# A change to a kernel

A Trainium2 kernel in Tile. Each change is traced through the code before it is run; then its result is given, and at the end why.

## The inputs

From the reference program:

~~~python
D_MODEL = 1024
BATCH = 1
SEQ = 256
DEPTH = 1
D_FF = 2816
A_HEADS = 8
A_HEAD_DIM = 64
A_WIDTH = A_HEADS * A_HEAD_DIM
MOBA_BLOCK = 256
MOBA_TOPK = 3
Q_CHUNK = 64
G_GROUPS = 8
G_CHUNK = 128
G_WIDTH = 512
G_GROUP_DIM = G_WIDTH // G_GROUPS
IN_WIDTH = 3 * A_WIDTH + 2 * G_WIDTH
N_BRANCHES = 2
EPS = 1e-6
kernel_name = "hybrid_moba_gmlp_macaron_block"
_drawn_inputs = setup_inputs
def setup_inputs(seed: int = 0) -> dict:
    key = jax.random.key(seed)
    ks = jax.random.split(key, 24)
    L, D = DEPTH, D_MODEL
    def w(k, shape, fan_in, mult=1.0):
        return jax.random.normal(k, shape, jnp.float32) * (mult * fan_in ** -0.5)
    def gain(k, shape):
        return 1.0 + 0.05 * jax.random.normal(k, shape, jnp.float32)
    def bias(k, shape, s=0.02):
        return s * jax.random.normal(k, shape, jnp.float32)
    return {
        "x": jax.random.normal(ks[0], (BATCH, SEQ, D), jnp.float32),
        "ffn1_norm": gain(ks[1], (L, D)),
        "ffn1_w_gate": w(ks[2], (L, D, D_FF), D),
        "ffn1_w_up": w(ks[3], (L, D, D_FF), D),
        "ffn1_w_down": w(ks[4], (L, D_FF, D), D_FF),
        "mix_norm": gain(ks[5], (L, D)),
        "w_in": w(ks[6], (L, D, IN_WIDTH), D),
        "gmlp_ln_g": gain(ks[7], (L, G_WIDTH)),
        "gmlp_ln_b": bias(ks[8], (L, G_WIDTH)),
        "gmlp_w_s": w(ks[9], (L, G_GROUPS, G_CHUNK, G_CHUNK), G_CHUNK, 0.5),
        "gmlp_b_s": 1.0 + bias(ks[10], (L, G_GROUPS, G_CHUNK), 0.05),
        "w_branch_attn": w(ks[11], (L, A_WIDTH, D), A_WIDTH),
        "w_branch_gmlp": w(ks[12], (L, G_WIDTH, D), G_WIDTH),
        "w_gate": w(ks[13], (L, D, N_BRANCHES * D), D),
        "b_gate": bias(ks[14], (L, N_BRANCHES * D)),
        "w_out": w(ks[15], (L, D, D), D),
        "ffn2_norm": gain(ks[16], (L, D)),
        "ffn2_w_gate": w(ks[17], (L, D, D_FF), D),
        "ffn2_w_up": w(ks[18], (L, D, D_FF), D),
        "ffn2_w_down": w(ks[19], (L, D_FF, D), D_FF),
        "final_norm": gain(ks[20], (D,)),
    }
def setup_inputs(seed=0):
    import zlib
    import numpy as np
    out = dict(_drawn_inputs(seed))
    spreads = {}
    factors = {'gmlp_ln_g': 8.0,
     'gmlp_ln_b': 34.678,
     'gmlp_b_s': 3.592,
     'b_gate': 8.0,
     'ffn2_norm': 3.061}
    for name, (base, spread) in spreads.items():
        noise = np.random.default_rng([zlib.crc32(name.encode()), seed]).standard_normal(out[name].shape)
        drawn = base * np.exp(spread * noise) if base else spread * noise
        out[name] = __import__('jax').numpy.asarray(drawn.astype(out[name].dtype))
    for name, factor in factors.items():
        out[name] = (out[name] * factor).astype(out[name].dtype)
    return out
~~~

## The kernel

This version passes the check below. Parts that the changes do not touch are left out, as marked.

~~~python
from contextlib import ExitStack
import numpy as np
import concourse.bass as bass
import concourse.tile as tile
from concourse import mybir
from concourse._compat import with_exitstack
from concourse.masks import make_identity
F32 = mybir.dt.float32
F32R = mybir.dt.float32r
BF16 = mybir.dt.bfloat16
AF = mybir.ActivationFunctionType
ALU = mybir.AluOpType
AX = mybir.AxisListType
PSUM = bass.MemoryType.PSUM
P = 128
D = 1024
S = 256
NT = S // P
DFF = 2816
KB = D // P
FB = DFF // P
HEADS = 8
HD = 64
AW = HEADS * HD
GG = 8
GW = 512
EPS = 1e-6
UC = 256
CH = 256
NC = DFF // CH
FIRST = 2
RING = 5
RAW = 7
DEEP = RING - 1
ALONE = RING - 2
PAIRED = RING - 3
SEVEN = (0, 2, 4, 6)
REST = [k for k in range(FB) if k // 2 not in SEVEN]
PLAIN = len(REST) // 2
WARM = 17
@with_exitstack
def block_kernel(ctx, tc, t, out):
    nc = tc.nc
    consts = ctx.enter_context(tc.tile_pool(name="consts", bufs=1))
    rawp = ctx.enter_context(tc.tile_pool(name="rawp", bufs=RAW))
    sump = ctx.enter_context(tc.tile_pool(name="sump", bufs=2))
    wp = ctx.enter_context(tc.tile_pool(name="wp", bufs=RING))
    act = ctx.enter_context(tc.tile_pool(name="act", bufs=1))
    tmp = ctx.enter_context(tc.tile_pool(name="tmp", bufs=2))
    small = ctx.enter_context(tc.tile_pool(name="small", bufs=4))
    psum = ctx.enter_context(tc.tile_pool(name="psum", bufs=8, space=PSUM))
    dram = ctx.enter_context(tc.tile_pool(name="dram", bufs=1, space=bass.MemoryType.DRAM))
    def bank(name):
        return psum.tile([P, 512], F32, tag="ps", name=name)
    def by_32(x):
        return x.rearrange("p (q t) -> p q t", t=32)
    def h_block(c):
        return h[:, c // 4, :, c % 4 * 32:(c % 4 + 1) * 32]
    ROW = S + 2 * CH
    front = act.tile([P, 2 * FB * S], F32, tag="aT", name="front")
    def load_front(queue, k, end, c0=0, c1=ROW):
        a, b = KB * (k + c0 > 0) + k * ROW + c0, KB + (end - 1) * ROW + c1
        queue.dma_start(front[:, a:b], t["first"][:, a:b])
    load_front(nc.sync, 0, 1, 0, S + CH)
    load_front(nc.scalar, 0, 1, S + CH, ROW)
    load_front(nc.sync, 1, 2)
    ident = consts.tile([P, P], F32, name="ident")
    make_identity(nc, ident)
    nhalf = consts.tile([P, 1], F32, name="nhalf")
    nc.vector.memset(nhalf, -0.5)
    eps = consts.tile([P, 1], F32, name="eps")
    nc.vector.memset(eps, EPS)
    ones = consts.tile([P, P], F32R, name="ones")
    nc.scalar.activation(ones, ident, AF.Identity, scale=0.0, bias=1.0)
    warm = small.tile([P, 1], F32, tag="warm", name="warm", bufs=1)
    nc.scalar.activation(warm, nhalf, AF.Silu)
    zeros = act.tile([P, S], BF16, tag="ws", name="zeros")
    nc.vector.memset(zeros, 0.0)
    wps = bank("warm")
    for i in range(WARM):
        nc.tensor.matmul(wps[:, :S], zeros[:, :P], zeros, start=True, stop=True)
    units = []
    def add_units(name, n):
        first = len(units)
        units.extend((name, i) for i in range(n))
        return first
    f1 = add_units("f1", 2 * NC)
    f1d = []
    for n in range(PLAIN):
        if n < len(SEVEN):
            f1d.append((len(units), n))
            units.extend([("f1s", n, "single"), ("f1s", n, "sums")])
        f1d.append((len(units), None))
        units.append(("f1d", n))
    mq, mk, mgv = (len(units) + i for i in range(3))
    units.extend((name, i) for i in range(2) for name in ("q", "k", "gv"))
    mu, mv = (add_units(name, 2) for name in ("u", "v"))
    mg = add_units("gate", 8)
    mb = len(units)
    units.extend([("bg", 0), ("ba", 0), ("bg", 1), ("ba", 1)])
    mo = add_units("out", 4)
    f2 = add_units("f2", 2 * NC)
    f2d = []
    for i in range(FB // 2):
        f2d.append(len(units))
        units.extend([("f2d", i, "single"), ("f2d", i, "sums")] if i in SEVEN else [("f2d", i)])
    def kind(i):
        return units[i][2] if len(units[i]) > 2 else None
    parts, raws = {}, {}
    fetched, done_to = [2 * FIRST], [2 * FIRST]
    hold = [None]
    def unit_tile(i):
        a, b = t[units[i][0]].shape[2:]
        shape = {"single": [P, 3, 2, 512], "sums": [P, 4, 2, 512]}.get(kind(i), [P, a, 2, b])
        parts[i] = wp.tile(shape, F32R, tag="w", name=f"w{i}")
    def half(i, hf):
        a = t[units[i][0]].shape[2]
        return slice(hf * a // 2, (hf + 1) * a // 2)
    def fetch_to(n):
        while fetched[0] < min(n, hold[0] or n, 2 * len(units)):
            i, hf = divmod(fetched[0], 2)
            fetched[0] += 1
            if kind(i) == "sums":
                continue
            name, u = units[i][:2]
            _, p, a, b = t[name].shape
            raws[i, hf] = rawp.tile([P, a // 2, b], F32, tag="raw", name=f"raw{i}_{hf}")
            nc.sync.dma_start(raws[i, hf], t[name][u][:, half(i, hf), :])
    def split_half(later=False):
        i, hf = divmod(done_to[0], 2)
        if hf == 0:
            unit_tile(i)
        fetch_to(done_to[0] + RAW)
        done_to[0] += 1
        if kind(i):
            return quarters(i, hf)
        w, sl = parts[i], half(i, hf)
        return split(w[:, sl, 0, :], w[:, sl, 1, :], raws.pop((i, hf)), later)
    def quarters(i, hf):
        w = parts[i]
        if kind(i) == "single":
            r = raws[i, hf].rearrange("p one (n c) -> p (one n) c", c=512)
            r, to = (r, w[:, 1:3]) if hf else (r[:, :1], w[:, :1])
        else:
            if hf == 0:
                (a, b), (c, d) = ([r[:, 0, n:n + 512] for n in (0, 512)] for r in [raws.pop((i - 1, k)) for k in range(2)])
                for k in range(2):
                    raws[i, k] = sump.tile([P, 2, 512], F32, tag="sum", name=f"sum{i}_{k}")
                first, second = raws[i, 0], raws[i, 1]
                nc.vector.tensor_add(first[:, 0], a, b)
                nc.vector.tensor_add(first[:, 1], b, d)
                nc.vector.tensor_add(second[:, 0], first[:, 0], d)
                nc.vector.tensor_add(second[:, 1], second[:, 0], c)
            r, to = raws.pop((i, hf)), w[:, 2 * hf:2 * hf + 2]
        return split(to[:, :, 0, :], to[:, :, 1, :], r)
    def split_to(n):
        while done_to[0] < 2 * min(n, len(units)):
            split_half()
        fetch_to(done_to[0] + RAW)
    def unit(i, ahead=PAIRED):
        split_to(i + 1 + ahead)
        return parts[i]
    def mm_high(ps, st, both, first, last):
        nc.tensor.matmul(ps, st, both.rearrange("p two n -> p (two n)"), start=first, stop=last)
    def mm_low(ps, st, both):
        n = both.shape[-1]
        nc.tensor.matmul(ps[:, n:], st, both[:, 0, :], start=False, stop=False)
    def by_passes(sides, ks=range(KB), K=KB):
        for k in ks:
            if k < K - 1:
                for ps, of in sides:
                    (sh, _), both = of(k)
                    mm_high(ps, sh, both, k == 0, False)
        for k in ks:
            for ps, of in sides:
                (_, sl), both = of(k)
                mm_low(ps, sl, both)
        if K - 1 in ks:
            for ps, of in sides:
                (sh, _), both = of(K - 1)
                mm_high(ps, sh, both, False, True)
    def mm3(ps, st, mv_, first, last):
        (sh, sl), (mh, ml) = st, mv_
        nc.tensor.matmul(ps, sh, mh, start=first, stop=False)
        nc.tensor.matmul(ps, sh, ml, start=False, stop=False)
        nc.tensor.matmul(ps, sl, mh, start=False, stop=last)
    def split(hi, lo, src, later=False):
        nc.scalar.copy(hi, src)
        def rest():
            nc.vector.tensor_sub(lo, src, hi.bitcast(F32))
        return rest if later else rest()
    def alloc_T(name, tags):
        return [act.tile([P, 4, 2, S], F32R, tag=tag, name=f"{name}{c}") for c, tag in enumerate(tags)]
    def both_of(nT, k):
        return nT[k // 4][:, k % 4]
    def block_of(nT, k):
        return both_of(nT, k)[:, 0, :], both_of(nT, k)[:, 1, :]
    def in_order():
        return tc.manual_schedule(engines={mybir.EngineType.DVE, mybir.EngineType.Activation})
    squares = {}
    def square(two, pair, name, tag=None):
        if pair == 0:
            squares[name] = act.tile([P, KB, S], F32, tag=tag, name=f"sq{name}")
        to = squares[name][:, 2 * pair:2 * pair + 2, :]
        if len(two.shape) == 4:
            to = to.rearrange("p b (q t) -> p b q t", t=32)
        nc.scalar.activation(to, two, AF.Square, scale=D ** -0.5)
    def token_sums(name, engine=nc.vector):
        sq = squares[name]
        for n in (4, 2, 1):
            engine.tensor_add(sq[:, :n, :], sq[:, :n, :], sq[:, n:2 * n, :])
    def sum_parts(name):
        sq = squares[name]
        squares[name] = tmp.tile([P, 2, S], F32R, tag="hg", name=f"sqp{name}")
        split(squares[name][:, 0, :], squares[name][:, 1, :], sq[:, 0, :])
    def token_factors(name):
        ps = bank(f"sums{name}")
        nc.tensor.matmul(ps, ones, squares.pop(name).rearrange("p two n -> p (two n)"), start=True, stop=True)
        ms = small.tile([P, NT], F32, tag="ms", name=f"ms{name}")
        for j in range(NT):
            so_far = EPS
            for q in range(2):
                own = tmp.tile([P, P], BF16, tag="own", name=f"own{name}{j}{q}", bufs=1)
                to = ms[:, j:j + 1] if q else small.tile([P, 1], F32, tag="ms1", name=f"ms1{name}{j}")
                nc.vector.tensor_tensor_reduce(own, ps[:, q * S + j * P:q * S + (j + 1) * P], ident, 1.0, so_far,
                                               op0=ALU.mult, op1=ALU.add, accum_out=to)
                so_far = to
        r = small.tile([P, NT], F32, tag="rstd", name=f"rstd{name}")
        nc.gpsimd.tensor_tensor(r, ms, nhalf.to_broadcast([P, NT]), op=ALU.pow)
        return [r[:, j:j + 1] for j in range(NT)]
    HALVES = ((0, 512), (512, 512))
    def high_part(nT, c, gain):
        nc.scalar.activation(by_32(block_of(nT, c)[0]), h_block(c), AF.Identity, scale=gain[:, c:c + 1])
    def low_part(nT, c, gain):
        hi, low = block_of(nT, c)
        nc.vector.scalar_tensor_tensor(by_32(low), h_block(c), gain[:, c:c + 1], by_32(hi).bitcast(F32),
                                       op0=ALU.mult, op1=ALU.subtract)
    def down_features(i0, n_units, both_of_k, scale, gain, nT, name, free, near, behind):
        acc = [bank(f"acc{name}{c}") for c in range(KB)]
        K = 2 * n_units
        def blocks(cs, ks):
            def of(c):
                def at(k):
                    w, sl = parts[i0 + k // 2], slice(c * P, (c + 1) * P)
                    return (w[:, k % 2, 0, sl], w[:, k % 2, 1, sl]), both_of_k(k)
                return at
            by_passes([(acc[c], of(c)) for c in cs], ks, K)
        far = n_units - near
        for i in range(far):
            unit(i0 + i, ALONE if i == far - 1 else PAIRED)
            for cs in ((range(4), range(4, 6), range(6, KB)) if i == 0 else (range(KB),)):
                blocks(cs, (2 * i, 2 * i + 1))
            for then in behind[i:i + 1]:
                then()
        lows = []
        for c in range(KB):
            blocks([c], range(2 * far, K))
            for q in range(2):
                nc.vector.scalar_tensor_tensor(h_block(c), by_32(acc[c][:, q * S:(q + 1) * S]), scale, h_block(c),
                                               op0=ALU.mult, op1=ALU.add)
            high_part(nT, c, gain)
            if c:
                low_part(nT, c - 1, gain)
            if c in (4, KB - 1):
                lows.append(split_half(True))
            if c % 2:
                pair = h[:, c // 4, :, (c - 1) % 4 * 32:(c % 4 + 1) * 32]
                square(pair.rearrange("p q (b t) -> p b q t", t=32), c // 2, name, free)
        low_part(nT, KB - 1, gain)
        for rest in lows:
            rest()
        token_sums(name)
        sum_parts(name)
    def product(banks, name, key, st, w, last):
        first = key not in banks
        if first:
            banks[key] = bank(f"acc{name}" + "_".join(map(str, key)))
        mm3(banks[key], st, w, first, last)
    def seven(name, at, i, tokens_of, acc, shared, ahead=DEEP):
        a, b, d = tokens_of(2 * i, 0), tokens_of(2 * i + 1, 0), tokens_of(2 * i + 1, 1)
        last = i == SEVEN[-1]
        def of(w, n):
            return w[:, n, 0, :], w[:, n, 1, :]
        def form(n):
            return tuple(hidden.forms[i][:, n, two, :] for two in range(2))
        w = unit(at, ahead)
        product(shared, name, (1,), a, of(w, 0), last)
        product(acc, name, (0, 0), b, of(w, 1), False)
        product(acc, name, (0, 512), form(3), of(w, 2), False)
        w = unit(at + 1, ahead)
        product(shared, name, (5,), form(0), of(w, 0), last)
        product(shared, name, (7,), form(1), of(w, 1), last)
        product(shared, name, (6,), form(2), of(w, 2), last)
        product(acc, name, (1, 0), d, of(w, 3), False)
    def settle_seven(name, shared, scale, hh):
        p1, p5, p6, p7 = (shared[n,] for n in (1, 5, 6, 7))
        both = sump.tile([P, 2, 512], F32, tag="sum", name=f"both{name}")
        m, u = both[:, 0], both[:, 1]
        def add(x, by, j, c0):
            to = hh[:, j, c0:c0 + 512]
            nc.vector.scalar_tensor_tensor(to, x, by, to, op0=ALU.mult, op1=ALU.add)
        nc.scalar.copy(u, p1)
        add(p1, scale, 0, 0)
        nc.vector.tensor_add(u, p6, u)
        nc.vector.tensor_add(m, p7, u)
        add(m, scale, 1, 0)
        def rest():
            nc.vector.tensor_add(u, p5, u)
            add(u, -scale, 0, 512)
            nc.vector.tensor_add(m, p5, m)
            add(m, -scale, 1, 512)
        return rest
    def down(at, part_of, scale, hh, name, done, cuts, behind):
        acc, shared = {}, {}
        K = 2 * len(at)
        near = K - 4
        def add(ps, j, c0, n):
            sl = slice(c0, c0 + n)
            nc.vector.scalar_tensor_tensor(hh[:, j, sl], ps, scale, hh[:, j, sl], op0=ALU.mult, op1=ALU.add)
        def tokens_of(k, j):
            return tuple(p[:, j * P:(j + 1) * P] for p in part_of(k))
        def ends(j, c0, k):
            return k == (K - 1 if (c0, 512) in cuts[j] else near - 1)
        for i in range(len(at) - 2):
            if i in SEVEN:
                seven(name, at[i], i, tokens_of, acc, shared)
                if i == SEVEN[-1]:
                    settle_seven(name, shared, scale, hh)()
            else:
                w = unit(at[i], DEEP)
                for kk in range(2):
                    for j in range(NT):
                        for c0, n in HALVES:
                            product(acc, name, (j, c0), tokens_of(2 * i + kk, j),
                                    tuple(w[:, kk, two, c0:c0 + n] for two in range(2)), ends(j, c0, 2 * i + kk))
            for then in behind[i:i + 1]:
                then()
        for j in range(NT):
            for c0, n in HALVES:
                if (c0, n) not in cuts[j]:
                    add(acc[j, c0], j, c0, n)
        for j in range(NT):
            for hf, (c0, n) in enumerate(cuts[j]):
                whole = (c0, n) in HALVES
                ps = acc[j, c0] if whole else bank(f"end{name}{j}{c0}")[:, :n]
                for i in range(len(at) - 2, len(at)):
                    for kk in range(2):
                        k = 2 * i + kk
                        w = unit(at[i])
                        mm3(ps, tokens_of(k, j), tuple(w[:, kk, two, c0:c0 + n] for two in range(2)),
                            not whole and k == near, k == K - 1)
                add(ps, j, c0, n)
                done(hh, j, hf)
    def chunk(i0, nT, name, c, us=range(2), ps=None, apart=1, ahead=ALONE):
        if ps is None:
            ps = [bank(f"{name}_{c}{j}") for j in range(NT)]
        for u in us:
            w = unit(i0 + 2 * c + apart * u, ahead)
            for k in range(4):
                for j in range(NT):
                    st = tuple(p[:, j * P:(j + 1) * P] for p in block_of(nT, 4 * u + k))
                    mm3(ps[j], st, (w[:, k, 0, :], w[:, k, 1, :]), u + k == 0, u == 1 and k == 3)
        return ps
    def from_way(to, way):
        squares32 = way.rearrange("(q r) a n -> r q a n", r=32)
        for a in range(4):
            nc.sync.dma_start(to[32 * a:32 * a + 32], squares32[:, :, a, :])
    def by_token(way):
        return way.rearrange("(j p) a n -> p j (a n)", p=P)
    def settle_in(to, back):
        to = to.rearrange("p k two (q c) -> p two q k c", c=32)
        split(to[:, 0], to[:, 1], back.rearrange("p q (k c) -> p q k c", c=32))
    class Hidden:
        def __init__(self, name):
            self.name = name
            self.aT = act.tile([P, FB, 2, S], F32R, tag="aT", name=f"{name}h")
            self.turned, self.way, self.back, self.forms = {}, {}, {}, {}
        def glu(self, c, ps, rs):
            self.turned[c] = tmp.tile([P, NT, CH], F32, tag="hg", name=f"{self.name}t{c}")
            for j in range(NT):
                sg = tmp.tile([P, CH], F32, tag="s", name=f"{self.name}s{c}{j}")
                nc.scalar.activation(sg, ps[j][:, :CH], AF.Silu, scale=rs[j])
                a = tmp.tile([P, CH], F32, tag="a", name=f"{self.name}a{c}{j}")
                nc.vector.scalar_tensor_tensor(a, ps[j][:, CH:], rs[j], sg, op0=ALU.mult, op1=ALU.mult)
                nc.vector.transpose(self.turned[c][:, j, :], a)
        def blocks(self, p):
            return min(4, FB - 4 * p)
        def leave(self, c):
            p, e = divmod(c, 2)
            n = 32 * self.blocks(p)
            if e == 0:
                self.way[p] = dram.tile([S, 4, n], F32, name=f"{self.name}way{p}")
            nc.sync.dma_start(by_token(self.way[p])[:, :, CH * e:CH * (e + 1)], self.turned.pop(c))
        def arrive(self, p):
            n = 32 * self.blocks(p)
            beside = dict(tag="back", bufs=1) if n == P else dict(tag="hg")
            self.back[p] = tmp.tile([P, S // 32, n], F32, name=f"{self.name}back{p}", **beside)
            from_way(self.back[p], self.way.pop(p))
        def form_behind(self, c, tags):
            p, odd = divmod(c - 4, 2)
            for i in SEVEN if p >= 0 and not odd else ():
                if i // 2 == p:
                    n = SEVEN.index(i)
                    if n % 2 == 0:
                        self.two = act.tile([P, 2, 4, 2, P], F32R, tag=tags[n // 2], name=f"{self.name}forms{n}")
                    self.form(p, i % 2, self.two[:, n % 2])
        def form(self, p, e, to):
            def of(j, k):
                return self.back[p][:, 4 * j:4 * j + 4, 64 * e + 32 * k:64 * e + 32 * (k + 1)]
            f = tmp.tile([P, 4, P], F32, tag="form", name=f"{self.name}form{p}{e}", bufs=1)
            of_f = [f[:, n].rearrange("p (q c) -> p q c", c=32) for n in range(4)]
            nc.vector.tensor_sub(of_f[0], of(1, 1), of(1, 0))
            nc.vector.tensor_sub(of_f[1], of(0, 0), of(1, 0))
            nc.vector.scalar_tensor_tensor(of_f[2], of_f[0], -1.0, of(0, 0), op0=ALU.mult, op1=ALU.subtract)
            nc.vector.tensor_add(of_f[3], of_f[2], of(0, 1))
            split(to[:, :, 0, :], to[:, :, 1, :], f)
            self.forms[2 * p + e] = to
        def settle(self, p):
            settle_in(self.aT[:, 4 * p:4 * p + self.blocks(p)], self.back.pop(p))
        def move(self, c):
            if c:
                self.leave(c - 1)
            if c > 2:
                (self.arrive if c % 2 else self.settle)((c - 3) // 2)
        def rest(self):
            last = NC // 2
            def first():
                self.leave(NC - 1)
                self.arrive(last - 1)
                self.arrive(last)
            return [first, lambda: self.settle(last - 1), lambda: self.settle(last)]
    nT = alloc_T("n1", ("nA", "nB"))
    def inputs_of(rows):
        return rows.rearrange("p (k c) -> p k c", k=KB)[:, :, :S]
    for i in range(FIRST):
        unit_tile(i)
    for k in range(KB):
        if k > 1:
            load_front(nc.sync, k, k + 1)
        row = front[:, KB + k * ROW:KB + (k + 1) * ROW]
        x, w, g = row[:, :S], row[:, S:], front[:, k:k + 1]
        x_hi, x_lo = block_of(nT, k)
        hi, lo = (parts[k // 4][:, k % 4, q, :] for q in range(2))
        def x_high():
            nc.scalar.activation(x_hi, x, AF.Identity, scale=g)
        def x_low():
            nc.vector.scalar_tensor_tensor(x_lo, x, g, x_hi.bitcast(F32), op0=ALU.mult, op1=ALU.subtract)
        with in_order():
            x_high()
            if k == 0:
                nc.vector.tensor_copy(hi[:, :CH], w[:, :CH])
                nc.scalar.copy(hi[:, CH:], w[:, CH:])
            else:
                nc.scalar.copy(hi, w)
            x_low()
            for c in (slice(0, CH), slice(CH, 2 * CH)) if k == 0 else (slice(0, 2 * CH),):
                nc.vector.tensor_sub(lo[:, c], w[:, c], hi[:, c].bitcast(F32))
    fetch_to(2 * FIRST + 6)
    sums = [[bank(f"f1_0{j}") for j in range(NT)]]
    for k in range(KB):
        hi, lo = (parts[k // 4][:, k % 4, q, :] for q in range(2))
        st = [tuple(p[:, j * P:(j + 1) * P] for p in block_of(nT, k)) for j in range(NT)]
        for c in (slice(0, CH), slice(CH, 2 * CH)) if k == 0 else (slice(0, 2 * CH),):
            for j in range(NT):
                nc.tensor.matmul(sums[0][j][:, c], st[j][0], hi[:, c], start=k + c.start == 0, stop=False)
        for j in range(NT):
            nc.tensor.matmul(sums[0][j], st[j][1], hi, start=False, stop=False)
        for j in range(NT):
            nc.tensor.matmul(sums[0][j], st[j][0], lo, start=False, stop=k == KB - 1)
    with in_order():
        x = inputs_of(front[:, KB:KB + KB * ROW])
# ... lines 472 to 477 left out
        sum_parts("1")
        sums.append(chunk(f1, nT, "f1", 1))
        rs = token_factors("1")
        sums.append(chunk(f1, nT, "f1", 2))
        hidden = Hidden("f1")
        for c in range(2):
            hidden.glu(c, sums[c], rs)
    ht1 = act.tile([P, NT, D], F32, tag="nD", name="ht1")
    for j in range(NT):
        nc.sync.dma_start(ht1[:, j, :], t["by_tokens"][j * P:(j + 1) * P, :])
    for c in range(2, NC):
        if c > 2:
            sums.append(chunk(f1, nT, "f1", c, ahead=DEEP))
            hidden.form_behind(c, ("h", "nC"))
            for moved in (1, 2, 3) if c == 3 else (c,):
                hidden.move(moved)
        hidden.glu(c, sums[c], rs)
    cols = consts.tile([P, 2 * KB + GG], F32, name="cols")
    nc.sync.dma_start(cols, t["cols"])
    gain2, gain3, bs = cols[:, :KB], cols[:, KB:2 * KB], cols[:, 2 * KB:]
    wsT = act.tile([P, GG, P], F32, tag="ws", name="wsT")
    nc.sync.dma_start(wsT, t["w_sT"])
    nc.gpsimd.affine_select(out=wsT, in_=wsT, compare_op=ALU.is_ge, fill=0.0, base=0,
                            pattern=[[0, GG], [1, P]], channel_multiplier=-1)
    mask = consts.tile([P, P], F32, name="mask")
    nc.gpsimd.memset(mask, 0.0)
    nc.gpsimd.affine_select(out=mask, in_=mask, compare_op=ALU.is_ge, fill=-3.0e38,
                            base=0, pattern=[[-1, P]], channel_multiplier=1)
    nT2 = alloc_T("n2", ("nA", "nB"))
    h = act.tile([P, 2, S // 32, P], F32, tag="h", name="h")
    with in_order():
        h_way = [dram.tile([S, 4, P], F32, name=f"hway{f}") for f in range(2)]
        means = {}
        def add(f, j, ps):
            x = ht1[:, j, f * 512:(f + 1) * 512]
            nc.vector.scalar_tensor_tensor(x, ps, 0.5, x, op0=ALU.mult, op1=ALU.add)
            turned_h = tmp.tile([P, NT, CH], F32, tag="hg", name=f"turnedh{f}{j}").rearrange("p a n -> p (a n)")
            nc.vector.transpose(turned_h, x)
            nc.sync.dma_start(by_token(h_way[f])[:, j], turned_h)
            ss = small.tile([P, 1], F32, tag="ss", name=f"ss2{f}{j}")
            sq = tmp.tile([P, 512], BF16, tag="sq", name=f"sq2{f}{j}", bufs=1)
            nc.scalar.activation(sq, x, AF.Square, scale=D ** -0.5, accum_out=ss)
            m = small.tile([P, 1], F32, tag="ms", name=f"ms2{f}{j}")
            nc.gpsimd.tensor_add(m, ss, means[j] if f else eps)
            means[j] = m
        def norm_parts(f):
            for c in range(4 * f, 4 * f + 4):
                high_part(nT2, c, gain2)
                low_part(nT2, c, gain2)
        rest = hidden.rest()
        acc, shared, settled = {}, {}, []
        def tokens_of(b, j):
            return tuple(p[:, j * P:(j + 1) * P] for p in (hidden.aT[:, b, 0, :], hidden.aT[:, b, 1, :]))
        for n, (at, s) in enumerate(f1d):
            ahead = 1 if len(SEVEN) * 2 - 2 <= n < len(SEVEN) * 2 else DEEP
            if s is not None:
                seven("down1", at, SEVEN[s], tokens_of, acc, shared, ahead)
                if s == len(SEVEN) - 1:
                    settled.append(settle_seven("down1", shared, 0.5, ht1))
            else:
                w = unit(at, ahead)
                slots = range(4 * units[at][1], 4 * units[at][1] + 4)
                ends = slots[-1] == 2 * len(REST) - 1
                for slot, j in [(x, j) for j in range(NT) for x in slots] if ends else [(x, j) for x in slots for j in range(NT)]:
                    f, b = divmod(slot, len(REST))
                    last = b == len(REST) - 1
                    product(acc, "down1", (j, f * 512), tokens_of(REST[b], j),
                            tuple(w[:, slot % 4, two, :] for two in range(2)), last)
                    if last:
                        add(f, j, acc[j, f * 512])
                        if j == NT - 1:
                            from_way(h[:, f], h_way[f])
                            if f == 0:
                                settled.pop()()
            for then in rest[n:n + 1]:
                then()
            if n == len(f1d) - 3:
                norm_parts(0)
        hold[0] = 2 * mg
        psq = chunk(mq, nT2, "q", 0, [0], apart=3)
        rs2 = []
        for j in range(NT):
            rs2.append(small.tile([P, 1], F32, tag=f"rstd2{j}", name=f"rstd2{j}", bufs=1))
            nc.gpsimd.tensor_tensor(rs2[j], means[j], nhalf, op=ALU.pow)
        psk = chunk(mk, nT2, "k", 0, [0], apart=3)
        norm_parts(1)
        psgv = chunk(mgv, nT2, "gv", 0, [0], apart=3)
        mixed = act.tile([P, 2 * FB, S], F32, tag="aT", name="mixed")
        mix_a, mix_b = mixed[:, :FB], mixed[:, FB:]
        def tokens(blocks):
            return blocks.rearrange("p (j a) t -> p j (a t)", j=NT)
        gates = tokens(mix_a[:, :2 * KB])
        gv, va, ut = tokens(mix_a[:, 16:20]), tokens(mix_b[:, 0:4]), tokens(mix_b[:, 4:8])
        lng, lnb = (mix[:, 20:22].rearrange("p a t -> p (a t)") for mix in (mix_a, mix_b))
        prob = [mix_b[:, 8:12, :].rearrange("p a (b n) -> p (a b) n", b=2), mix_b[:, 12:20, :]]
        gmT, = alloc_T("gm", ("nD",))
        gm_way, gm_turned = dram.tile([S, 4, P], F32, name="gmway"), (lng, lnb)
        on_way = [dram.tile([(j + 1) * P, 4, S], F32, name=f"on_way{j}") for j in range(NT)]
        turned, mix = [], []
        qk_way = [dram.tile([S, 4, P], F32, name=f"qkway{i}") for i in range(2)]
        qk_turned = [tokens(mix_b[:, b:b + 4]) for b in (8, 12)]
        def turn_qk(i, ps):
            by_tokens = tokens(mix_a[:, 8 + 4 * i:12 + 4 * i])
            for j in range(NT):
                nc.scalar.activation(by_tokens[:, j], ps[j], AF.Copy, scale=rs2[j])
                nc.vector.transpose(qk_turned[i][:, j], by_tokens[:, j])
        def scores(j):
            n = (j + 1) * P
            per = 512 // n
            pr2 = prob[j].rearrange("p (a two) n -> p a two n", two=2)
            for a0 in range(0, HEADS // 2, per):
                pair = [bank(f"sc{j}{a0}{two}") for two in range(2)]
                for a in range(per):
                    for two in range(2):
                        r = slice(two * HD, (two + 1) * HD)
                        c = slice((a0 + a) * 32, (a0 + a + 1) * 32)
                        nc.tensor.matmul(pair[two][:, a * n:(a + 1) * n], qT[r, a0 + a, j * P:(j + 1) * P],
                                         kT[r, :n // 32, c], start=True, stop=True)
                for two in range(2):
                    ps = pair[two].rearrange("p (a n) -> p a n", a=per)
                    to = pr2[:, a0:a0 + per, two, :]
                    if j:
                        nc.scalar.copy(to[:, :, :n - P], ps[:, :, :n - P])
                    nc.vector.tensor_add(to[:, :, n - P:], ps[:, :, n - P:],
                                         mask[:, None, :].to_broadcast([P, per, P]))
        def exponents(j):
            mx = small.tile([P, HEADS], F32, tag="mx", name=f"mx{j}")
            nc.vector.tensor_reduce(mx, prob[j], axis=AX.X, op=ALU.max)
            nm = small.tile([P, HEADS], F32, tag="nm", name=f"nm{j}")
            nc.vector.tensor_scalar(nm, mx, -(HD ** -0.5), None, op0=ALU.mult)
            sm = small.tile([P, HEADS], F32, tag="sm", name=f"sm{j}")
            for hd in range(HEADS):
                nc.scalar.activation(prob[j][:, hd, :], prob[j][:, hd, :], AF.Exp, bias=nm[:, hd:hd + 1],
                                     scale=HD ** -0.5, accum_out=sm[:, hd:hd + 1])
            return sm
        def probabilities(j, sm):
            n, pr = (j + 1) * P, prob[j]
            ri = small.tile([P, HEADS], F32, tag="ri", name=f"ri{j}")
            nc.vector.reciprocal(ri, sm)
            nc.vector.tensor_mul(pr, pr, ri[:, :, None].to_broadcast([P, HEADS, n]))
            turned.append(mix_a[:, 2 * KB:2 * KB + 4, :] if j == 0 else
                          act.tile([P, KB, S], F32, tag="nC", name="turned1"))
            nc.vector.transpose(turned[j].rearrange("p b (h c) -> p b h c", c=32),
                                pr.rearrange("p h (b c) -> p b h c", c=32))
        def to_keys(j):
            for b in range(4):
                nc.sync.dma_start(on_way[j][:, b, :].rearrange("(k r) n -> r k n", r=32),
                                  turned[j][32 * b:32 * (b + 1)])
        def by_keys(j):
            for t0 in range(j + 1):
                b0 = 8 + 4 * (j + t0)
                nc.sync.dma_start(mix_b[:, b0:b0 + 4, :], on_way[j][t0 * P:(t0 + 1) * P])
        def spatial():
            mix.extend(bank(f"mix{i}") for i in range(2))
            for g in range(GG):
                nc.tensor.matmul(mix[g // 4][:, g % 4 * P:(g % 4 + 1) * P], wsT[:, g, :],
                                 gv[:, :, g * HD:(g + 1) * HD], start=True, stop=True)
        def gated(j, i):
            c = slice(i * S, (i + 1) * S)
            m = tmp.tile([P, 4, HD], F32, tag="s", name=f"mixb{j}{i}")
            nc.vector.tensor_add(m, mix[i].rearrange("p (g j d) -> p j g d", g=4, j=NT)[:, j],
                                 bs[:, 4 * i:4 * i + 4, None].to_broadcast([P, 4, HD]))
            m2 = tmp.tile([P, S], F32, tag="a", name=f"gm{j}{i}")
            nc.vector.tensor_mul(m2, m.rearrange("p g d -> p (g d)"), ut[:, j, c])
            nc.vector.transpose(gm_turned[j][:, c], m2)
        def gate(g, ps):
            c = slice(g * 512, (g + 1) * 512)
            for j in reversed(range(NT)):
                nc.vector.scalar_tensor_tensor(gates[:, j, c], ps[j], rs2[j], gates[:, 0, c],
                                               op0=ALU.mult, op1=ALU.add)
                nc.scalar.activation(gates[:, j, c], gates[:, j, c], AF.Sigmoid)
        def attend(hp):
            po = bank(f"po{hp}")
            for a in range(2):
                hd = 2 * hp + a
                r, c = slice(a * HD, (a + 1) * HD), slice(hd * 32, (hd + 1) * 32)
                nc.tensor.matmul(po[r, :S], va[:, 0, hd * HD:(hd + 1) * HD], mix_b[:, 8:16, c],
                                 start=True, stop=False)
                nc.tensor.matmul(po[r, P:S], va[:, 1, hd * HD:(hd + 1) * HD], mix_b[:, 16:20, c],
                                 start=False, stop=True)
            split(aoT[:, hp, 0, :], aoT[:, hp, 1, :], po[:, :S])
        def layer_norm(j):
            st = small.tile([P, 6], F32, tag="st", name=f"st{j}")
            nc.vector.bn_stats(st, gv[:, j, :])
            mvr = small.tile([P, 2], F32, tag="mvr", name=f"mvr{j}")
            nc.vector.bn_aggr(mvr, st)
            ve = small.tile([P, 1], F32, tag="ve", name=f"ve{j}")
            nc.vector.tensor_scalar(ve, mvr[:, 1:2], EPS, None, op0=ALU.add)
            r = small.tile([P, 1], F32, tag="lnr", name=f"lnr{j}")
            nc.gpsimd.tensor_tensor(r, ve, nhalf, op=ALU.pow)
            nc.vector.scalar_tensor_tensor(gv[:, j, :], gv[:, j, :], mvr[:, 0:1], lng, op0=ALU.subtract, op1=ALU.mult)
            nc.vector.scalar_tensor_tensor(gv[:, j, :], gv[:, j, :], r, lnb, op0=ALU.mult, op1=ALU.add)
        chunk(mq, nT2, "q", 0, [1], psq, 3)
        turn_qk(0, psq)
# ... lines 672 to 675 left out
        q_back = tmp.tile([P, S // 32, P], F32, tag="back", name="qback", bufs=1)
        from_way(q_back, qk_way[0])
        qk = act.tile([P, 2, 4 * S], F32, tag="nC", name="qk")
# ... lines 679 to 681 left out
        nc.sync.dma_start(lnb, t["ln_b"].to_broadcast([P, GW]))
        hold[0] = None
        fetch_to(done_to[0] + RAW)
        chunk(mgv, nT2, "gv", 0, [1], psgv, 3)
# ... lines 686 to 700 left out
        sums = [exponents(j) for j in range(NT)]
# ... lines 702 to 717 left out
        gm_back = tmp.tile([P, S // 32, P], F32, tag="back", name="gmback", bufs=1)
# ... lines 719 to 723 left out
        m_way = [dram.tile([S, 4, UC // 4], F32, name=f"mway{p}") for p in range(4)]
        m_turned = {}
        m_back = [mix_b[:, b:b + 2].rearrange("p a (q n) -> p (a q) n", n=UC // 4) for b in (8, 10, 12, 14)]
        def branch(ps, w, of, j, c):
            for k in range(4):
                st = tuple(p[:, j * P:(j + 1) * P] for p in block_of([of], k))
                mm3(ps, st, tuple(w[:, k, two, c] for two in range(2)), k == 0, k == 3)
        def settle(p):
            for b in range(2):
                k = 2 * p + b
                settle_in(mT[k // 4][:, k % 4:k % 4 + 1], m_back[p][:, :, b * 32:(b + 1) * 32])
        def merge(hf):
            w = unit(mb + 2 * hf, ALONE)
            for j in range(NT):
                ps = bank(f"pg{hf}{j}")
                branch(ps, w, gmT, j, slice(512))
                m = gates[:, j, D + 512 * hf:D + 512 * (hf + 1)]
                nc.vector.tensor_mul(m, ps, m)
                if hf:
                    settle(j)
            w = unit(mb + 2 * hf + 1, PAIRED if hf else ALONE)
            for p in (2 * hf, 2 * hf + 1):
                m_turned[p] = tmp.tile([P, NT, UC], F32, tag="hg", name=f"mt{p}")
# ... lines 747 to 766 left out
        sums = [chunk(f2, nT3, "f2", 0), chunk(f2, nT3, "f2", 1, [0])]
        rs = token_factors("3")
        chunk(f2, nT3, "f2", 1, [1], sums[1])
        squares32 = act.tile([P, KB, KB, 32], F32, tag="nB", name="squares32")
# ... lines 771 to 775 left out
    hd = dram.tile([S, D], F32, name="hd")
    ht = act.tile([P, NT, D], F32, tag="nA", name="ht")
    for c in range(2, NC):
        ps = chunk(f2, nT3, "f2", c, ahead=DEEP)
# ... lines 780 to 791 left out
        elif c == 7:
            gain4 = act.tile([P, D], F32, tag="ws", name="gain4")
# ... lines 794 to 796 left out
    def done3(new, j, i):
        c0, n = last_cuts[j][i]
        sl = slice(c0, c0 + n)
        if i == 0:
            o[j] = act.tile([P, 2 * D], F32, tag=f"n{'CD'[j]}", name=f"o{j}")
        last = c0 + n == D
        ss = small.tile([P, 1], F32, tag="ss", name=f"ss4{j}{i}")
        sq = tmp.tile([P, 512], BF16, tag="sq", name=f"sq4{j}{i}", bufs=1)
# ... lines 805 to 810 left out
        if not last:
            m = small.tile([P, 1], F32, tag="ms", name=f"ms4{j}{i}")
# ... lines 813 to 815 left out
        r = small.tile([P, 1], F32, tag="rstd", name=f"rstd4{j}")
        nc.gpsimd.tensor_tensor(r, ss, nhalf, op=ALU.pow)
        y, rows = o[j][:, :D], slice(j * P, (j + 1) * P)
# ... lines 819 to 831 left out
def _packed(inputs):
    def cols(w, k, c):
        kk, n = w.shape
        return w.reshape(kk // P, P, n // c, c).transpose(2, 1, 0, 3)
    def by_half(w):
        return w.reshape(2, KB // 2, P, -1).transpose(0, 2, 1, 3)
    def rows(w):
        kk, n = w.shape
        return w.reshape(kk // (2 * P), 2, P, n).transpose(0, 2, 1, 3)
    def columns(g, n):
        return g.reshape(n, P).T
# ... lines 843 to 855 left out
    def chunks(w):
        return w.reshape(2, 4, P, -1, 512).transpose(3, 0, 2, 1, 4).reshape(-1, P, 4, 512)
    turned = np.arange(D).reshape(4, 2, 4, P // 4).transpose(1, 0, 2, 3).reshape(-1)
    down1 = a["ffn1_w_down"][0][hidden][:, turned]
    first = np.concatenate([columns(a["ffn1_norm"][0][order], KB), by_k.reshape(P, -1)], 1)
# ... lines 861 to 881 left out
def kernel(**inputs):
# ... lines 883 to 886 left out
    for name, a in _packed(inputs).items():
        arrays[f"in_{name}"] = a
        t[name] = nc.dram_tensor(f"in_{name}", a.shape, mybir.dt.from_np(a.dtype), kind="ExternalInput").ap()
    out = nc.dram_tensor("out_dram", (S, D), F32, kind="ExternalOutput").ap()
# ... lines 891 to 896 left out
~~~

## The check

Each version is built for the chip and then run in the instruction-level simulator with its race detector on. The run must end, and the outputs must be finite and agree with the reference within bounds. A version can fail by a data race, a semaphore race, a deadlock, NaN or inf, wrong values, a read of memory that it has not written, or a refusal by the build. The simulator fills memory that was never written with NaN and refuses most reads of bytes that still belong to an earlier tile. Tile gives a tile its slot at its first write; tiles of one tag take their slots in the order in which the code first writes them, while other ready work may be reordered; a deadlock over slots is found when the kernel is built.

## Change 1, to the kernel above

~~~diff
--- before.py
+++ after.py
@@ -184,6 +184,23 @@
         nc.tensor.matmul(ps, sh, mh, start=first, stop=False)
         nc.tensor.matmul(ps, sh, ml, start=False, stop=False)
         nc.tensor.matmul(ps, sl, mh, start=False, stop=last)
+    def passes(job, rows, phase):
+        ps, (sh, sl), (mh, ml), first, last = job
+        for i, (st, mv_) in enumerate(((sh, mh), (sh, ml), (sl, mh))):
+            yield lambda i=i, st=st, mv_=mv_: nc.tensor.matmul(
+                ps, st[rows], mv_[rows], start=first and phase == 0 and i == 0, stop=last and phase == 1 and i == 2)
+    def products(jobs):
+        jobs = list(jobs)
+        top, bottom = slice(0, P // 2), slice(P // 2, P)
+        while jobs:
+            if len(jobs) == 1 or jobs[0][0] is jobs[1][0]:
+                mm3(*jobs.pop(0))
+                continue
+            a, b = jobs.pop(0), jobs.pop(0)
+            for phase, (x, y) in enumerate(((top, bottom), (bottom, top))):
+                for one, other in zip(passes(a, x, phase), passes(b, y, phase)):
+                    one()
+                    other()
     def split(hi, lo, src, later=False):
         nc.scalar.copy(hi, src)
         def rest():
@@ -275,7 +292,7 @@
         first = key not in banks
         if first:
             banks[key] = bank(f"acc{name}" + "_".join(map(str, key)))
-        mm3(banks[key], st, w, first, last)
+        return banks[key], st, w, first, last
     def seven(name, at, i, tokens_of, acc, shared, ahead=DEEP):
         a, b, d = tokens_of(2 * i, 0), tokens_of(2 * i + 1, 0), tokens_of(2 * i + 1, 1)
         last = i == SEVEN[-1]
@@ -284,14 +301,16 @@
         def form(n):
             return tuple(hidden.forms[i][:, n, two, :] for two in range(2))
         w = unit(at, ahead)
-        product(shared, name, (1,), a, of(w, 0), last)
-        product(acc, name, (0, 0), b, of(w, 1), False)
-        product(acc, name, (0, 512), form(3), of(w, 2), False)
+        jobs = [product(shared, name, (1,), a, of(w, 0), last),
+                product(acc, name, (0, 0), b, of(w, 1), False),
+                product(acc, name, (0, 512), form(3), of(w, 2), False)]
+        products(jobs[:2])
         w = unit(at + 1, ahead)
-        product(shared, name, (5,), form(0), of(w, 0), last)
-        product(shared, name, (7,), form(1), of(w, 1), last)
-        product(shared, name, (6,), form(2), of(w, 2), last)
-        product(acc, name, (1, 0), d, of(w, 3), False)
+        jobs += [product(shared, name, (5,), form(0), of(w, 0), last),
+                 product(shared, name, (7,), form(1), of(w, 1), last),
+                 product(shared, name, (6,), form(2), of(w, 2), last),
+                 product(acc, name, (1, 0), d, of(w, 3), False)]
+        products(jobs[2:])
     def settle_seven(name, shared, scale, hh):
         p1, p5, p6, p7 = (shared[n,] for n in (1, 5, 6, 7))
         both = sump.tile([P, 2, 512], F32, tag="sum", name=f"both{name}")
@@ -328,11 +347,9 @@
                     settle_seven(name, shared, scale, hh)()
             else:
                 w = unit(at[i], DEEP)
-                for kk in range(2):
-                    for j in range(NT):
-                        for c0, n in HALVES:
-                            product(acc, name, (j, c0), tokens_of(2 * i + kk, j),
-                                    tuple(w[:, kk, two, c0:c0 + n] for two in range(2)), ends(j, c0, 2 * i + kk))
+                products(product(acc, name, (j, c0), tokens_of(2 * i + kk, j),
+                                 tuple(w[:, kk, two, c0:c0 + n] for two in range(2)), ends(j, c0, 2 * i + kk))
+                         for kk in range(2) for j in range(NT) for c0, n in HALVES)
             for then in behind[i:i + 1]:
                 then()
         for j in range(NT):
@@ -356,10 +373,9 @@
             ps = [bank(f"{name}_{c}{j}") for j in range(NT)]
         for u in us:
             w = unit(i0 + 2 * c + apart * u, ahead)
-            for k in range(4):
-                for j in range(NT):
-                    st = tuple(p[:, j * P:(j + 1) * P] for p in block_of(nT, 4 * u + k))
-                    mm3(ps[j], st, (w[:, k, 0, :], w[:, k, 1, :]), u + k == 0, u == 1 and k == 3)
+            products((ps[j], tuple(p[:, j * P:(j + 1) * P] for p in block_of(nT, 4 * u + k)),
+                      (w[:, k, 0, :], w[:, k, 1, :]), u + k == 0, u == 1 and k == 3)
+                     for k in range(4) for j in range(NT))
         return ps
     def from_way(to, way):
         squares32 = way.rearrange("(q r) a n -> r q a n", r=32)
@@ -538,17 +554,23 @@
                 w = unit(at, ahead)
                 slots = range(4 * units[at][1], 4 * units[at][1] + 4)
                 ends = slots[-1] == 2 * len(REST) - 1
+                jobs = []
                 for slot, j in [(x, j) for j in range(NT) for x in slots] if ends else [(x, j) for x in slots for j in range(NT)]:
                     f, b = divmod(slot, len(REST))
                     last = b == len(REST) - 1
-                    product(acc, "down1", (j, f * 512), tokens_of(REST[b], j),
-                            tuple(w[:, slot % 4, two, :] for two in range(2)), last)
+                    jobs.append(product(acc, "down1", (j, f * 512), tokens_of(REST[b], j),
+                                        tuple(w[:, slot % 4, two, :] for two in range(2)), last))
                     if last:
-                        add(f, j, acc[j, f * 512])
+                        if ends or j:
+                            products(jobs)
+                            jobs = []
+                        for of in (j,) if ends else range(NT) if j else ():
+                            add(f, of, acc[of, f * 512])
                         if j == NT - 1:
                             from_way(h[:, f], h_way[f])
                             if f == 0:
                                 settled.pop()()
+                products(jobs)
             for then in rest[n:n + 1]:
                 then()
             if n == len(f1d) - 3:
~~~

### Trace

1. The diff, hunk by hunk.
- Hunk 1 adds `passes` and `products`. Two jobs on different PSUM tiles are cut into K = 64 halves (`top` = partitions 0–63, `bottom` = 64–127) and interleaved in two phases. TensorE only, pool tag "ps".
- Hunk 2: `product` returns a job instead of issuing `mm3`.
- Hunk 3: `seven` issues two jobs, calls `unit(at + 1, ahead)`, then issues five. The job on `of(w, 2)` of unit `at` (tag "w") moves behind that call.
- Hunk 4: the plain units of `down` issue eight jobs through `products`.
- Hunk 5: `chunk` issues eight jobs a unit, paired as `ps[0]`, `ps[1]`.
- Hunk 6: the `f1d` loop collects jobs, flushes them at `last`, and moves `add(0, 0, ...)` next to `add(0, 1, ...)`.

2. Flags. One pair (a, b) issues a-top0, b-bottom0, a-top1, b-bottom1, a-top2, b-bottom2, then a-bottom0, b-top0, a-bottom1, b-top1, a-bottom2, b-top2. `start=first and phase == 0 and i == 0` is the first write of each bank, and it covers 128 output partitions × 512 columns. The other five writes add. The lambda binds `i`, `st`, `mv_` by default argument; `ps`, `rows` and `phase` are fixed per generator. The sum over both halves equals the K = 128 product of `mm3`, apart from rounding order.

3. Operand legality. `st[rows]` is [64, 128] and `mv_[rows]` is [64, 512], both F32R in SBUF, both starting at partition 0 or both at 64. The Trainium skill, "TensorE: Matmul & The Clock Gate", states that the row position follows the start partition of both operands at 0/32/64/96, so 0 and 64 are allowed. The output is one bank of 512 fp32. Whether float32r has a further limit under row tiling, the Trainium skill does not say.

4. Pairing in `chunk`. Jobs run (k0,j0), (k0,j1), …, (k3,j1), so each pair is `ps[0]` with `ps[1]`, two tiles of tag "ps" and so two banks. `jobs[0][0] is jobs[1][0]` is false and the split path is taken. `first` is `u + k == 0` and `last` is `u == 1 and k == 3`, as before. The first call is `sums.append(chunk(f1, nT, "f1", 1))`.

5. Do two row tiles write one bank with nothing between them? The first pair of that call, in issue order:
- m1 `ps[0]` rows 0–63, m2 `ps[1]` rows 64–127
- m3, m5 `ps[0]` rows 0–63; m4, m6 `ps[1]` rows 64–127
- m7 `ps[0]` rows 64–127, m8 `ps[1]` rows 0–63

At any neighbouring two, the banks differ: (m5, m6), (m6, m7), (m7, m8). The row tiles at the turn are top, bottom, bottom, top. Bank `ps[1]` is written by m6 from the bottom tile and by m8 from the top tile, with only m7 between them. Bank `ps[0]` is written by m5 (top) and m7 (bottom), with only m6 between them. All write partitions 0–127, so every quadrant is shared.

6. What orders m5 before m7, and m6 before m8? No semaphore: the code adds none, and Tile gives two TensorE instructions queue order only, which is enough except across row tiles. The Trainium skill, "PSUM — Partial Sum Buffer", states that different row tiles may not access one bank at the same time, that software has to synchronise them, and that two such writes raise the collision error. Matmuls start and complete in program order, but that allows overlap: m7 may start before m5 has drained. One could argue that m7 shares its tile with m6, so it streams only after m6 has streamed, and m6 ends after m5. That leaves the drain of m5 and m6, which overlaps the fill of the following matmul: m7 enters as m6 drains, and m8 on the top tile, free since m5, starts right behind m7 while m6 still writes `ps[1]`. No line closes this window.

7. The same turn recurs between pairs. Pair k ends with m11 `ps[0]` bottom, m12 `ps[1]` top; pair k+1 opens with `ps[0]` top, then `ps[1]` bottom. The second of those follows m12 in bank `ps[1]` from the other tile with one matmul between. The pattern holds for k = 0 to 3 in every unit and every chunk c = 1 to 10, so it does not depend on the schedule of other engines.

8. Slots in `seven`: can the held-back job deadlock tag "w"? RING = 5 and DEEP = 4. `unit(at, 4)` splits through at+4, five live tiles. `unit(at + 1, 4)` now writes tile at+5 in code before the last read of tile `at` (job 3). Tile at+5 needs the slot of `at`, released after job 3. Job 3 is paired with the (5,) job, which reads unit at+1, split already, and `form(0)`. Those matmuls do not depend on unit at+5. In `down` the scheduler can delay the split until the release. In the `f1d` loop the code lies inside `with in_order():`, a manual schedule of DVE and Activation: the `nc.scalar.copy` into at+5 holds the Activation queue until the slot frees. The matmuls that free it need only work traced earlier (splits of at, at+1, the forms, `hidden.aT` blocks `2 * i` and `2 * i + 1`), plus PSUM banks. So the wait resolves if the banks are there.

9. Banks in `f1d`. Order: s0, plain0, s1, plain1, s2, plain2, s3, plain3, …; REST has 22 − 8 = 14 blocks, PLAIN = 7. The first `seven` asks for (1), (0,0), (0,512), (5), (7), (6), (1,0): seven banks of eight. They are freed by the `glu` reads of chunks 9 and 10, traced before. The eighth, (1,512), is first written at slot 14 (unit 3), as before. First-write order is unchanged, and with eight banks for these eight tiles no cycle appears.

10. Hunk 6 by hand. Unit 3 has slots 12–15, `ends` false. Slot 13 is f = 0, b = 13, `last`. At j = 0 nothing is flushed and `()` skips the add. At j = 1 four jobs are flushed as pairs (0,0)/(1,0), both adds follow, then `from_way` and `settled.pop()()`. Slots 14 and 15 go out in the closing `products(jobs)`. Unit 6 has slots 24–27, `ends` true: four jobs on one bank object take the `mm3` path, then `add(1, j, ...)`. Each add is traced after its matmuls, and `means[j]` is set at f = 0 before f = 1 reads it.

11. `down`: pairs are (j,0)/(j,512), different banks, `ends` unchanged. In `seven` the fifth job of `jobs[2:]`, (1,0), goes through `mm3` alone. `last_cuts` and most of `done3` are left out and are not changed by the diff.

12. Weighing. Values, flags, slots and first writes hold (steps 2, 8 to 11). A build refusal of K = 64 float32r is possible and would come first, but no printed line or stated rule points to it. The unsynchronised writes of two row tiles into one bank are present on every schedule, first in `chunk(f1, nT, "f1", 1)` at m5/m7 and m6/m8. A pass needs the detector to accept the intervening matmul as ordering. The forecast is a PSUM bank conflict reported as a data race.

Verdict before the run: it fails with a data race (chance of passing: 30 in 100).

### Result

The version failed with a data race.

~~~text
PsumBankConflict: PSUM bank conflict (core 0): PE WRITE(f1_10_283) and the earlier PE WRITE(f1_10_283) both use PSUM bank 1, partitions 0-31, and nothing orders them: the earlier instruction is PE instruction #89 and engine PE is only synchronized with PE instructions through #0. PSUM collision: two Tensor Engine matmuls from different row tiles (stationary operands at SBUF partitions 0 and 64, tiling mode 64x128) write the same PSUM bank quadrant (partitions 0-127 and 0-127) without ordering. The PE array runs different row tiles of one tiling mode concurrently; on trn2 this is NRT error 1004 (PSUM_COLLISION) at 4 or more fp32 columns per matmul and silently wrong sums at 1-2 columns.
Prior Instruction I-309 :  PE Matmult out=[dt.float32@f1_10_283_set:[[512, 128], [1, 512]]] in=[dt.float32r@w2_254_set:[[4096, 64], [1, 512]], dt.float32r@n10_120_set+256:[[2048, 64], [1, 128]]] start_tensor_calc=False stop_tensor_calc=False tile_size=(64, 128) tile_position=(0, 0) 
Current Instruction I-311 :  PE Matmult out=[dt.float32@f1_10_283_set:[[512, 128], [1, 512]]] in=[dt.float32r@w2_254_set+262144:[[4096, 64], [1, 512]], dt.float32r@n10_120_set+131072:[[2048, 64], [1, 128]]] start_tensor_calc=False stop_tensor_calc=False tile_size=(64, 128) tile_position=(64, 0) 
~~~

## Trying a fix

Step 6 of the trace found this fault. I-309 is its m5, the `ps[0]` matmul at tile_position (0, 0), and I-311 is m7 at (64, 0). Both write f1_10_283 in bank 1, and PE is synchronized only through #0. Step 7's turn between pairs needs a cure too.

~~~diff
--- before.py
+++ after.py
@@ -190,16 +190,29 @@
             yield lambda i=i, st=st, mv_=mv_: nc.tensor.matmul(
                 ps, st[rows], mv_[rows], start=first and phase == 0 and i == 0, stop=last and phase == 1 and i == 2)
+    sides = {}
     def products(jobs):
         jobs = list(jobs)
-        top, bottom = slice(0, P // 2), slice(P // 2, P)
+        rows = slice(0, P // 2), slice(P // 2, P)
         while jobs:
             if len(jobs) == 1 or jobs[0][0] is jobs[1][0]:
+                if jobs[0][3]:
+                    sides.pop(id(jobs[0][0]), None)
                 mm3(*jobs.pop(0))
                 continue
-            a, b = jobs.pop(0), jobs.pop(0)
-            for phase, (x, y) in enumerate(((top, bottom), (bottom, top))):
-                for one, other in zip(passes(a, x, phase), passes(b, y, phase)):
-                    one()
-                    other()
+            x, y = (None if job[3] else sides.get(id(job[0])) for job in jobs[:2])
+            turn = x is not None and x == y
+            if x is None:
+                x = 0 if y is None else 1 - y
+            pair = [(jobs.pop(0), x)] + ([] if turn else [(jobs.pop(0), 1 - x)])
+            for phase in range(2):
+                if phase:
+                    for job, _ in pair:
+                        col = job[2][0][:, :1]
+                        nc.vector.tensor_copy(col, col.bitcast(F32))
+                for step in zip(*[passes(job, rows[side ^ phase], phase) for job, side in pair]):
+                    for issue in step:
+                        issue()
+            for job, side in pair:
+                sides[id(job[0])] = 1 - side
     def split(hi, lo, src, later=False):
         nc.scalar.copy(hi, src)
@@ -305,5 +318,5 @@
                 product(acc, name, (0, 0), b, of(w, 1), False),
                 product(acc, name, (0, 512), form(3), of(w, 2), False)]
-        products(jobs[:2])
+        products(jobs)
         w = unit(at + 1, ahead)
         jobs += [product(shared, name, (5,), form(0), of(w, 0), last),
@@ -311,5 +324,5 @@
                  product(shared, name, (6,), form(2), of(w, 2), last),
                  product(acc, name, (1, 0), d, of(w, 3), False)]
-        products(jobs[2:])
+        products(jobs[3:])
     def settle_seven(name, shared, scale, hh):
         p1, p5, p6, p7 = (shared[n,] for n in (1, 5, 6, 7))
~~~

The in-place copy of one `mh` column waits for m5 and m6, and m7 and m8 read it, so semaphores order each turn. `sides` starts each pair on the tile where its banks ended. The copies join the VectorE queue, where `seven`'s held-back third job would close a cycle with unit at+5; it now goes out first. Values stay the same. Full-array matmuls beside half-array ones in one bank, and the order inside manual schedules, remain risks. Chance of passing: 66 in 100.

The patched version passed the check.

The run confirms that the build and the race detector accept the column copies as ordering; nothing was run on a chip. The patch cures the fault: each change of half in a bank now waits. It gives up overlap. `seven`'s third job returns to `mm3`, a job whose bank ended on its partner's side runs its halves alone, and TensorE waits at every turn. No run tested the `seven` hunk alone.

## Why change 1 failed

The rule is the one that step 6 takes from the Trainium skill, "PSUM — Partial Sum Buffer": row tiles of one tiling mode that share a bank × quadrant need ordering from software. Before the change `mm3` used all 128 rows, so these banks saw no second row tile. `scores` does use two row tiles, but gives each its own bank, `pair[two]`.

The skill page records error 1004 for such writes from 4 columns up, and these have 512; this sequence on a chip is not run.

The trace in hindsight. The forecast was right, by the real cause. Steps 5 and 6 decided it.

Step 9 is false in "freed by the `glu` reads of chunks 9 and 10": at two banks a chunk these free at most four of the seven; the others come free earlier.

The result settles that the build accepts K = 64 float32r (step 3), finds no slot deadlock (steps 8 and 9), and that one matmul in between does not count as ordering (step 12). The sums of steps 2, 10 and 11 were not compared for this version. The patched version keeps `passes` and hunk 6 and passed with right values, though its order of matmuls differs. Step 4's "first call" passed over left-out lines; the message confirms it.

To carry over. When matmuls of different row tiles of one tiling mode write the same quadrant of one PSUM bank, list those writes with the start partitions of their operands and look for a semaphore wait or an explicit drain at every change of row tile. Program order on TensorE, even with a matmul to another bank in between, is not that wait.
